# Expert bias rows in the MoE loop: three rotating SBUF buffers with one load semaphore each, zeroed in stages and loaded earlier

A Trainium2 kernel in raw Bass, reviewed for correctness before it was run.

## The reference

~~~python
import jax, jax.numpy as jnp
from jax import lax
import numpy as np
D_MODEL = 1024
BATCH = 1
SEQ = 256
DEPTH = 1
CHUNK = 64
ROPE_THETA = 10000.0
NORM_EPS = 1e-6
MLA_HEADS = 8
MLA_Q_LORA = 384
MLA_KV_LORA = 256
MLA_NOPE = 128
MLA_ROPE = 64
MLA_V = 128
MLA_QK = MLA_NOPE + MLA_ROPE
MLA_Q_BLOCK = 128
DSA_HEADS = 8
DSA_HEAD_DIM = 128
IDX_HEADS = 8
IDX_HEAD_DIM = 64
IDX_ROPE = 32
DSA_TOPK_MAX = 256
DSA_Q_BLOCK = 16
N_BRANCHES = 2
IN_SPLIT_SIZES = (
    MLA_Q_LORA,
    MLA_KV_LORA,
    MLA_ROPE,
    3 * DSA_HEADS * DSA_HEAD_DIM,
    IDX_HEADS * IDX_HEAD_DIM,
    IDX_HEAD_DIM,
    IDX_HEADS,
    N_BRANCHES * D_MODEL,
)
D_IN = (MLA_Q_LORA + MLA_KV_LORA + MLA_ROPE + 3 * DSA_HEADS * DSA_HEAD_DIM
        + IDX_HEADS * IDX_HEAD_DIM + IDX_HEAD_DIM + IDX_HEADS + N_BRANCHES * D_MODEL)
N_EXPERTS = 32
MOE_TOP_K = 4
D_EXPERT = 1024
SWIGLU_LIMIT = 7.0
SWIGLU_ALPHA = 1.702
MOE_BLOCK = 128
kernel_name = "hybrid_mla_dsa_gated_moe_block"
def rms_norm(x, g):
    xf = x.astype(jnp.float32)
    y = xf * lax.rsqrt(jnp.mean(xf * xf, axis=-1, keepdims=True) + NORM_EPS)
    return (y * g.astype(jnp.float32)).astype(x.dtype)
def rope(x, pos, rot_dim):
    half = rot_dim // 2
    inv_freq = ROPE_THETA ** (-jnp.arange(half, dtype=jnp.float32) / half)
    ang = pos.astype(jnp.float32)[:, None] * inv_freq[None, :]
    cos = jnp.cos(ang)[:, None, :].astype(x.dtype)
    sin = jnp.sin(ang)[:, None, :].astype(x.dtype)
    x1, x2, xp = x[..., :half], x[..., half:rot_dim], x[..., rot_dim:]
    return jnp.concatenate([x1 * cos - x2 * sin, x2 * cos + x1 * sin, xp], axis=-1)
def split_cols(proj):
    points, acc = [], 0
    for s in IN_SPLIT_SIZES[:-1]:
        acc += s
        points.append(acc)
    return jnp.split(proj, points, axis=-1)
def mla_attention(c_q, c_kv, k_r, q_lora_g, kv_lora_g, w_uq, w_uk, w_uv, pos):
    B, S, _ = c_q.shape
    cq = rms_norm(c_q, q_lora_g)
    ckv = rms_norm(c_kv, kv_lora_g)
    q = (cq @ w_uq).reshape(B, S, MLA_HEADS, MLA_QK)
    q = jnp.concatenate([q[..., :MLA_NOPE], rope(q[..., MLA_NOPE:], pos, MLA_ROPE)], axis=-1)
    q = q * (MLA_QK ** -0.5)
    k_nope = (ckv @ w_uk).reshape(B, S, MLA_HEADS, MLA_NOPE)
    k_rope = rope(k_r[:, :, None, :], pos, MLA_ROPE)
    k = jnp.concatenate([k_nope, jnp.broadcast_to(k_rope, (B, S, MLA_HEADS, MLA_ROPE))], axis=-1)
    v = (ckv @ w_uv).reshape(B, S, MLA_HEADS, MLA_V)
    key_chunk = pos // CHUNK
    n_blocks = S // MLA_Q_BLOCK
    def block(i):
        q_blk = lax.dynamic_slice_in_dim(q, i * MLA_Q_BLOCK, MLA_Q_BLOCK, axis=1)
        q_chunk = lax.dynamic_slice_in_dim(key_chunk, i * MLA_Q_BLOCK, MLA_Q_BLOCK)
        s = jnp.einsum('bqhd,bkhd->bhqk', q_blk, k).astype(jnp.float32)
        mask = key_chunk[None, :] <= q_chunk[:, None]
        s = jnp.where(mask[None, None], s, -jnp.inf)
        p = jax.nn.softmax(s, axis=-1).astype(v.dtype)
        return jnp.einsum('bhqk,bkhd->bqhd', p, v)
    o = lax.map(block, jnp.arange(n_blocks))
    return o.transpose(1, 0, 2, 3, 4).reshape(B, S, MLA_HEADS * MLA_V)
def dsa_attention(qkv, q_idx, k_idx, w_idx, pos, top_k):
    B, S, _ = qkv.shape
    q, k, v = jnp.split(qkv.reshape(B, S, 3, DSA_HEADS, DSA_HEAD_DIM), 3, axis=2)
    q, k, v = q[:, :, 0], k[:, :, 0], v[:, :, 0]
    q = rope(q, pos, DSA_HEAD_DIM) * (DSA_HEAD_DIM ** -0.5)
    k = rope(k, pos, DSA_HEAD_DIM)
    qi = rope(q_idx.reshape(B, S, IDX_HEADS, IDX_HEAD_DIM), pos, IDX_ROPE) * (IDX_HEAD_DIM ** -0.5)
    ki = rope(k_idx[:, :, None, :], pos, IDX_ROPE)[:, :, 0, :]
    wi = w_idx * (IDX_HEADS ** -0.5)
    key_chunk = pos // CHUNK
    n_blocks = S // DSA_Q_BLOCK
    gather_rows = jax.vmap(lambda kb, ib: kb[ib])
    def block(i):
        start = i * DSA_Q_BLOCK
        qi_b = lax.dynamic_slice_in_dim(qi, start, DSA_Q_BLOCK, axis=1)
        wi_b = lax.dynamic_slice_in_dim(wi, start, DSA_Q_BLOCK, axis=1)
        q_b = lax.dynamic_slice_in_dim(q, start, DSA_Q_BLOCK, axis=1)
        q_chunk = lax.dynamic_slice_in_dim(key_chunk, start, DSA_Q_BLOCK)
        raw = jnp.einsum('bqhd,bsd->bqhs', qi_b, ki)
        score = jnp.einsum('bqh,bqhs->bqs', wi_b, jax.nn.relu(raw)).astype(jnp.float32)
        admissible = key_chunk[None, :] <= q_chunk[:, None]
        score = jnp.where(admissible[None], score, -jnp.inf)
        _, sel = lax.top_k(score, top_k)
        valid = (sel // CHUNK) <= q_chunk[None, :, None]
        k_sel = gather_rows(k, sel)
        v_sel = gather_rows(v, sel)
        s = jnp.einsum('bqhd,bqkhd->bqhk', q_b, k_sel).astype(jnp.float32)
        s = jnp.where(valid[:, :, None, :], s, -jnp.inf)
        p = jax.nn.softmax(s, axis=-1).astype(v.dtype)
        return jnp.einsum('bqhk,bqkhd->bqhd', p, v_sel)
    o = lax.map(block, jnp.arange(n_blocks))
    return o.transpose(1, 0, 2, 3, 4).reshape(B, S, DSA_HEADS * DSA_HEAD_DIM)
def moe_ffn(xn, w_router, b_router, w_gate_up, b_gate_up, w_down, b_down):
    B, S, D = xn.shape
    T = B * S
    xt = xn.reshape(T, D)
    logits = (xt @ w_router + b_router).astype(jnp.float32)
    top_vals, top_idx = lax.top_k(logits, MOE_TOP_K)
    gates = jax.nn.softmax(top_vals, axis=-1)
    A = T * MOE_TOP_K
    e_flat = top_idx.reshape(A)
    tok_flat = jnp.arange(A, dtype=jnp.int32) // MOE_TOP_K
    g_flat = gates.reshape(A)
    order = jnp.argsort(e_flat)
    e_s, tok_s, g_s = e_flat[order], tok_flat[order], g_flat[order]
    counts = jax.ops.segment_sum(jnp.ones((A,), jnp.int32), e_flat, num_segments=N_EXPERTS)
    offsets = jnp.cumsum(counts) - counts
    padded = ((counts + MOE_BLOCK - 1) // MOE_BLOCK) * MOE_BLOCK
    pad_end = jnp.cumsum(padded)
    pad_off = pad_end - padded
    dest = pad_off[e_s] + jnp.arange(A, dtype=jnp.int32) - offsets[e_s]
    P = A + N_EXPERTS * MOE_BLOCK
    n_blocks = P // MOE_BLOCK
    tok_buf = jnp.full((P,), T, jnp.int32).at[dest].set(tok_s)
    g_buf = jnp.zeros((P,), jnp.float32).at[dest].set(g_s)
    blk_start = jnp.arange(n_blocks, dtype=jnp.int32) * MOE_BLOCK
    blk_expert = jnp.minimum(jnp.searchsorted(pad_end, blk_start, side='right'), N_EXPERTS - 1)
    x_pad = jnp.concatenate([xt, jnp.zeros((1, D), xt.dtype)], axis=0)
    def expert_block(args):
        toks, e = args
        xb = x_pad[toks]
        h = xb @ w_gate_up[e] + b_gate_up[e]
        gate = jnp.minimum(h[:, :D_EXPERT], SWIGLU_LIMIT)
        lin = jnp.clip(h[:, D_EXPERT:], -SWIGLU_LIMIT, SWIGLU_LIMIT)
        glu = gate * jax.nn.sigmoid(SWIGLU_ALPHA * gate)
        return ((lin + 1.0) * glu) @ w_down[e] + b_down[e]
    y = lax.map(expert_block, (tok_buf.reshape(n_blocks, MOE_BLOCK), blk_expert))
    y = y.reshape(P, D) * g_buf[:, None].astype(y.dtype)
    out = jnp.zeros((T + 1, D), y.dtype).at[tok_buf].add(y)[:T]
    return out.reshape(B, S, D)
def setup_inputs(seed: int = 0) -> dict:
    key = jax.random.key(seed)
    ks = jax.random.split(key, 20)
    def w(k, shape, fan_in):
        return jax.random.normal(k, shape, jnp.float32) * (fan_in ** -0.5)
    def gain(k, shape):
        return 1.0 + 0.05 * jax.random.normal(k, shape, jnp.float32)
    def bias(k, shape, scale=0.01):
        return scale * jax.random.normal(k, shape, jnp.float32)
    L = DEPTH
    return {
        "x": jax.random.normal(ks[0], (BATCH, SEQ, D_MODEL), jnp.float32),
        "norm_attn_g": gain(ks[1], (L, D_MODEL)),
        "w_in": w(ks[2], (L, D_MODEL, D_IN), D_MODEL),
        "q_lora_g": gain(ks[3], (L, MLA_Q_LORA)),
        "kv_lora_g": gain(ks[4], (L, MLA_KV_LORA)),
        "w_uq": w(ks[5], (L, MLA_Q_LORA, MLA_HEADS * MLA_QK), MLA_Q_LORA),
        "w_uk": w(ks[6], (L, MLA_KV_LORA, MLA_HEADS * MLA_NOPE), MLA_KV_LORA),
        "w_uv": w(ks[7], (L, MLA_KV_LORA, MLA_HEADS * MLA_V), MLA_KV_LORA),
        "w_o_mla": w(ks[8], (L, MLA_HEADS * MLA_V, D_MODEL), MLA_HEADS * MLA_V),
        "w_o_dsa": w(ks[9], (L, DSA_HEADS * DSA_HEAD_DIM, D_MODEL), DSA_HEADS * DSA_HEAD_DIM),
        "b_gate": bias(ks[10], (L, N_BRANCHES * D_MODEL), 0.1),
        "w_out": w(ks[11], (L, D_MODEL, D_MODEL), D_MODEL),
        "norm_ffn_g": gain(ks[12], (L, D_MODEL)),
        "w_router": w(ks[13], (L, D_MODEL, N_EXPERTS), D_MODEL),
        "b_router": bias(ks[14], (L, N_EXPERTS)),
        "w_gate_up": w(ks[15], (L, N_EXPERTS, D_MODEL, 2 * D_EXPERT), D_MODEL),
        "b_gate_up": bias(ks[16], (L, N_EXPERTS, 2 * D_EXPERT)),
        "w_down": w(ks[17], (L, N_EXPERTS, D_EXPERT, D_MODEL), D_EXPERT),
        "b_down": bias(ks[18], (L, N_EXPERTS, D_MODEL)),
        "norm_final_g": gain(ks[19], (D_MODEL,)),
    }
def reference(x, norm_attn_g, w_in, q_lora_g, kv_lora_g, w_uq, w_uk, w_uv, w_o_mla, w_o_dsa,
              b_gate, w_out, norm_ffn_g, w_router, b_router, w_gate_up, b_gate_up, w_down,
              b_down, norm_final_g):
    B, S, D = x.shape
    pos = jnp.arange(S, dtype=jnp.int32)
    top_k = min(DSA_TOPK_MAX, S // 4)
    for l in range(DEPTH):
        h = rms_norm(x, norm_attn_g[l])
        proj = h @ w_in[l]
        c_q, c_kv, k_r, qkv, q_idx, k_idx, w_idx, gate_cols = split_cols(proj)
        y_a = mla_attention(c_q, c_kv, k_r, q_lora_g[l], kv_lora_g[l],
                            w_uq[l], w_uk[l], w_uv[l], pos) @ w_o_mla[l]
        y_b = dsa_attention(qkv, q_idx, k_idx, w_idx, pos, top_k) @ w_o_dsa[l]
        g = jax.nn.sigmoid(gate_cols + b_gate[l]).reshape(B, S, N_BRANCHES, D)
        merged = g[:, :, 0, :] * y_a + g[:, :, 1, :] * y_b
        x = x + merged @ w_out[l]
        hn = rms_norm(x, norm_ffn_g[l])
        x = x + moe_ffn(hn, w_router[l], b_router[l], w_gate_up[l], b_gate_up[l],
                        w_down[l], b_down[l])
    return rms_norm(x, norm_final_g)
_drawn_inputs = setup_inputs
def setup_inputs(seed=0):
    import zlib
    import numpy as np
    out = dict(_drawn_inputs(seed))
    spreads = {}
    factors = {'q_lora_g': 2.893, 'b_gate_up': 8.0, 'b_down': 8.0}
    for name, (base, spread) in spreads.items():
        noise = np.random.default_rng([zlib.crc32(name.encode()), seed]).standard_normal(out[name].shape)
        drawn = base * np.exp(spread * noise) if base else spread * noise
        out[name] = __import__('jax').numpy.asarray(drawn.astype(out[name].dtype))
    for name, factor in factors.items():
        out[name] = (out[name] * factor).astype(out[name].dtype)
    return out
~~~

## The kernel before

This version passed the check below.

Parts that the change does not touch are left out, as marked.

~~~python
import concourse.bass as bass
from concourse import mybir
from contextlib import ExitStack
D_MODEL = 1024
SEQ = 256
CHUNK = 64
NORM_EPS = 1e-6
ROPE_THETA = 10000.0
HEADS = 8
HD = 128
Q_LORA = 384
KV_LORA = 256
MLA_ROPE = 64
MLA_QK = HD + MLA_ROPE
IDX_HEADS = 8
IDX_DIM = 64
IDX_ROPE = 32
TOP_K = SEQ // 4
N_EXPERTS = 32
MOE_TOP_K = 4
D_EXPERT = 1024
SWIGLU_LIMIT = 7.0
SWIGLU_ALPHA = 1.702
P = 128
T = SEQ // P
KD = D_MODEL // P
COLS = 512
W_LAT = Q_LORA + KV_LORA + MLA_ROPE
W_IDX = IDX_HEADS * IDX_DIM + IDX_DIM + IDX_HEADS
C_QKV = W_LAT
C_IDX = C_QKV + 3 * HEADS * HD
C_GATE = C_IDX + W_IDX
D_IN = C_GATE + 2 * D_MODEL
LATC = W_LAT // 2
IDXC = W_IDX // 2
SLOTS = 64
ASSIGNED = SEQ * MOE_TOP_K
MAX_EXTRA = (ASSIGNED - 1) // SLOTS
EXTRA_COLS = 16
assert MAX_EXTRA < EXTRA_COLS
MASKED = -(2.0 ** 100)
TAKEN = -(2.0 ** 127)
RING = 6
RINGW = 4096
CONST = {}
# ... lines 46 to 52 left out
CONST_W = _at
def hybrid_block_kernel(nc, x, norm_attn_g, w_in, q_lora_g, kv_lora_g, w_uq, w_uk, w_uv, w_o_mla, w_o_dsa,
# ... lines 55 to 58 left out
    ALU = mybir.AluOpType
    ACT = mybir.ActivationFunctionType
    AX = mybir.AxisListType.X
# ... lines 62 to 72 left out
    dn_v = w_down.rearrange("a e (h p k) n -> (a e) h p k n", h=2, k=4)
    bgu_v = b_gate_up.rearrange("a e (n c) -> (a e) n c", c=COLS)
    bdn_v = b_down.rearrange("a e n -> (a e) n")
    READER = {"lat0": "lat01", "lat1": "lat11", "idx0": "idx01", "idx1": "idx11", "uqn": "qn3", "uqr": "qr1",
              "ukv": "vm11"}
    READER.update({f"qkv{c}": (f"qk{c}1" if c < 4 else f"v{c - 4}1") for c in range(6)})
    READER.update({f"gate{c}": f"gate{c}1" for c in range(4)})
    READER.update({f"{u}{c}": f"{n}{c}1" for u, n in (("oa", "ya"), ("ob", "yb"), ("wo", "xo")) for c in range(2)})
    UNITS = list(READER)
    DMAS = {"uqn": 3, "uqr": 3, "ukv": 2}
    NU = len(UNITS)
    loaded = [0] * RING
    UNIT = {}
    for n, name in enumerate(UNITS):
        s = n % RING
        loaded[s] += 16 * DMAS.get(name, 1)
        UNIT[name] = (s, loaded[s], UNITS[n - RING] if n >= RING else None)
    LOADS, PLACES, PERIOD = 6, 9, 3
    GU_LOADS = 4
    freed = [(NU + j) % RING for j in range(RING)]
    SPARE_A, SPARE_B, SPARE_C = RING, RING + 1, RING + 2
    ORDER = [SPARE_A, SPARE_B] + freed + [SPARE_C]
    LAST_FRONT = {s: READER[UNITS[NU - RING + j]] for j, s in enumerate(freed)}
# ... lines 96 to 103 left out
    QK = [(c, t) for c in range(4) for t in range(T)]
# ... lines 105 to 109 left out
    NH = 2 * HEADS
    BETWEEN = {1 + 2 * n: ("v", n // T, n % T) for n in range(2 * T)}
# ... lines 112 to 117 left out
    for t in range(T):
        tiles += [f"mT{t}{q}" for q in range(2)] + [f"xo{c}{t}" for c in range(2)]
        if t == T - 1:
            tiles[-1:-1] = ["nT00", "nT01"]
    tiles += ["logits", "nT10", "nT11", "rank", "count", "gT"]
    NBANK = 8
    ROUTING = {"logits": 7, "nT10": 4, "nT11": 5, "rank": 5, "count": 4, "gT": 6}
    TILE, USES = {}, [0] * NBANK
# ... lines 126 to 129 left out
    with ExitStack() as ctx:
        def sb(name, cols, parts=P, dt=fp32):
            return ctx.enter_context(nc.sbuf_tensor(name, [parts, cols], dt))
        def sem(name):
            return ctx.enter_context(nc.semaphore(name))
# ... lines 135 to 144 left out
        mem_lt = sb("mem_lt", 1280)
        roped = sb("roped", 3 * COLS)
        rot_a = sb("rot_a", COLS)
        rot_b = sb("rot_b", COLS)
        att = sb("att", 7 * 3 * P)
        kr_pad = sb("kr_pad", T * 3 * MLA_ROPE)
        ki_pad = sb("ki_pad", T * 3 * IDX_DIM)
# ... lines 152 to 157 left out
        N_ATT, N_LAT, N_FFN, N_OUT = 0, T, 3 * T, 4 * T
# ... lines 159 to 161 left out
        table_i = sb("table_i", 2 * EXTRA_COLS, 1, i32)
        def const(name, t=None):
            a, w = CONST[name]
            if t is None:
                return cst[:, a:a + w]
            w //= T
            return cst[:, a + t * w:a + (t + 1) * w]
        ident = const("ident")
        X = resid[:, :].rearrange("p (t d) -> p t d", t=T)
        HT = hT_m[:, :].rearrange("p (k n) -> p k n", k=KD)
        H = mem_q[:, :].rearrange("p (t d) -> p t d", t=T)
        QI = mem_q[:, 0:1024].rearrange("p (g n) -> p g n", g=4)
        QT = mem_q[:, :].rearrange("p (h n) -> p h n", h=HEADS)
        IDX = mem_k[:, 0:T * W_IDX].rearrange("p (t d) -> p t d", t=T)
        KI = mem_k[:, 1280:1280 + 2 * SEQ].rearrange("p (e n) -> p e n", e=2)
        KT = mem_k[:, :].rearrange("p (h n) -> p h n", h=HEADS)
        gain_ffn = mem_k[:, 0:D_MODEL]
        gain_out = mem_lt[:, 0:D_MODEL]
        LAT = mem_v[:, 0:T * W_LAT].rearrange("p (t d) -> p t d", t=T)
        VD = mem_v[:, :].rearrange("p (t d) -> p t d", t=T)
        MG = VD
        HN = VD
        QN = mem_qn[:, :].rearrange("p (h n) -> p h n", h=HEADS)
        lora_gain = mem_qr[:, 0:Q_LORA + KV_LORA]
        QR = mem_qr[:, :].rearrange("p (g n) -> p g n", g=4)
        gain_attn = mem_kv[:, 0:D_MODEL]
        KN = mem_kv[:, 0:2048].rearrange("p (h n) -> p h n", h=HEADS)
        VM = mem_kv[:, 2048:4096].rearrange("p (t d) -> p t d", t=T)
        G = mem_kv[:, :].rearrange("p (t d) -> p t d", t=T)
        gate_bias = [mem_qr[:, 0:COLS], mem_qr[:, COLS:2 * COLS], mem_lt[:, 0:COLS], mem_lt[:, COLS:2 * COLS]]
        LT = mem_lt[:, :].rearrange("p (k n) -> p k n", k=5)
        KR = krT[:, :].rearrange("p (e n) -> p e n", e=2)
        S = [att[:, 3 * P * b:3 * P * (b + 1)] for b in range(2)]
        PR = [att[:, 3 * P * (2 + b):3 * P * (3 + b)] for b in range(3)]
        PT = [att[:, 3 * P * (5 + b):3 * P * (6 + b)] for b in range(2)]
        RELU = [att[:, COLS * b:COLS * (b + 1)] for b in range(2)]
        q_rot = [att[:, COLS * (2 + t):COLS * (3 + t)] for t in range(T)]
        w_rt = att[:, 0:KD * N_EXPERTS].rearrange("p (k n) -> p k n", k=KD)
        b_rt = att[:, KD * N_EXPERTS:(KD + 1) * N_EXPERTS]
        XG = att[:, 512:1024]
        XGT = att[:, 1024:1536].rearrange("p (k s) -> p k s", k=4)
        GC = att[:, 1536:2048]
        AC = att[:, 2048:2560]
        junk = att[:, 1536:2560]
        SG = roped[:, 0:512]
        Y_0 = roped[:, 0:512]
        ACT_T = roped[:, 512:1024].rearrange("p (k s) -> p k s", k=4)
        BIAS = roped[:, 1024:1536]
        Y = rot_b[:, :]
        PGT = mem_qr[:, 0:512].rearrange("p (h n) -> p h n", h=2)
        GP = mem_qr[:, 512:640].rearrange("p (t s) -> p t s", t=T)
        PG = mem_qr[:, 640:1024].rearrange("p (t s) -> p t s", t=T)
        place = [(r[:, 0:RINGW // 2], r[:, RINGW // 2:RINGW]) for r in ring]
        place += [(mem_kv[:, 0:2048], mem_kv[:, 2048:4096]), (mem_q[:, :], mem_qn[:, :]), (hT_m[:, :], mem_k[:, :])]
        whole = [r[:, :] for r in ring] + [mem_kv[:, :], None, None]
        def by_te(ap):
            return ap.rearrange("p (t e) -> p t e", t=T)
        TE = T * N_EXPERTS
        LGE, CH, GT_, R1, DX, IX, U2, VG = [krT[:, n * TE:(n + 1) * TE] for n in range(8)]
        _r = [0]
        def small(cols):
            _r[0] += cols
            return score[:, _r[0] - cols:_r[0]]
        LPAD, LREP = [small(T * (N_EXPERTS + MOE_TOP_K)) for _ in range(2)]
        REP = small(T * 8)
        nmx, gs, grs, W1, GW = [small(T) for _ in range(5)]
        NB, EXTRA_END, EXTRA_AT = [small(N_EXPERTS) for _ in range(3)]
        assert _r[0] <= 3 * P
        ET = GC
        ER = sel_mask[:, 0:EXTRA_COLS + 1]
        LGE3, CH3, GT3, R13, DX3, LPAD3, LREP3, REP3 = [by_te(a) for a in (LGE, CH, GT_, R1, DX, LPAD, LREP, REP)]
        LG3 = LPAD3[:, :, 0:N_EXPERTS]
        kr_pad3 = kr_pad[:, :].rearrange("p (t d) -> p t d", t=T)
        ki_pad3 = ki_pad[:, :].rearrange("p (t d) -> p t d", t=T)
        bank = [ctx.enter_context(nc.psum_tensor(f"bank{b}", [P, COLS], fp32)) for b in range(NBANK)]
        BG, BL, BY, BM = bank[4], bank[5], bank[6], bank[7]
        def ps(name):
            return bank[TILE[name][0]]
        unit_loaded = [sem(f"unit_loaded{s}") for s in range(RING)]
        load_used = [sem(f"load_used{j}") for j in range(LOADS)]
        psum_full = [sem(f"psum_full{b}") for b in range(NBANK)]
        psum_emptied = [sem(f"psum_emptied{b}") for b in range(NBANK)]
        const_in = sem("const_in")
        ident_in = sem("ident_in")
        x_in = [sem(f"x_in{t}") for t in range(T)]
        gain_in = sem("gain_in")
        lora_in = sem("lora_in")
        gate_bias_in = sem("gate_bias_in")
        router_in = sem("router_in")
        out_gain_in = sem("out_gain_in")
        b_down_in = sem("b_down_in")
        bias_in = sem("bias_in")
        squares = sem("squares")
        means = sem("means")
        roots = sem("roots")
        rstd_ready = sem("rstd_ready")
        h_ready = sem("h_ready")
        lat_ready = sem("lat_ready")
        idx_roped = sem("idx_roped")
        kr_roped = sem("kr_roped")
        tok_roped = sem("tok_roped")
        relu_used = sem("relu_used")
        masked = sem("masked")
        exped = sem("exped")
        normed = sem("normed")
        gate_sig = sem("gate_sig")
        merged = sem("merged")
        resid_done = sem("resid_done")
        hf_ready = sem("hf_ready")
        hn_ready = sem("hn_ready")
        logits_in = sem("logits_in")
        router_exp = sem("router_exp")
        chosen = sem("chosen")
        table = sem("table")
        gates_in = sem("gates_in")
        pads_zero = sem("pads_zero")
        zeroed = sem("zeroed")
        dve_step = sem("dve_step")
        p_ready = sem("p_ready")
# ... lines 281 to 284 left out
        xgT_sb = sem("xgT_sb")
        bias_used = sem("bias_used")
        h_done = sem("h_done")
        clipped = sem("clipped")
# ... lines 289 to 313 left out
        def loads_landed(m, r, j):
            n = LOADS * r + j
            s = ORDER[n % PLACES]
            each = 16 if whole[s] is not None else 32
            before = loaded[s] if s < RING else 0
            return s, before + each * (n // PLACES + 1) + each * 2 * m
        def over_extra(eng, prepare, item, n_extra):
# ... lines 321 to 325 left out
        def over_extra_by_period(eng, prepare, item, n_extra):
            m0, r0 = divmod(N_EXPERTS, PERIOD)
            with eng.If(n_extra > 0):
                prepare()
                with eng.Fori(0, MAX_EXTRA // PERIOD) as g:
                    for k in range(PERIOD):
                        dm, r = divmod(r0 + k, PERIOD)
                        with eng.If(g * PERIOD + k < n_extra):
                            item(g + (m0 + dm), r, g * PERIOD + k)
        def load_n_extra(eng):
            eng.wait_ge(table, 1)
# ... lines 337 to 339 left out
        def tok(t):
            return slice(t * P, (t + 1) * P)
        @block.sync
        def _(sp):
            def load(name, parts):
                slot, _, before = UNIT[name]
                if before:
                    wait_full(sp, READER[before])
                for dst, src in parts(ring[slot]):
                    sp.dma_start(dst, src).then_inc(unit_loaded[slot], 16)
            def cols(view, a, n, k):
                return lambda r: [(r[:, 0:k * n].rearrange("p (k n) -> p k n", k=k), view[:, :, a:a + n])]
            for t in range(T):
                sp.dma_start(X[:, t, :], x_v[:, t, :]).then_inc(x_in[t], 16)
            for c in range(2):
                load(f"lat{c}", cols(w_in_v, c * LATC, LATC, KD))
# ... lines 356 to 359 left out
            load("uqr", lambda r: [(r[:, k * 512:(k + 1) * 512].rearrange("p (h c) -> p h c", c=MLA_ROPE),
                                    uq_v[:, k, :, HD:MLA_QK]) for k in range(3)])
            load("ukv", lambda r: [(r[:, v * 2048:(v + 1) * 2048].rearrange("p (k n) -> p k n", k=2), w)
                                   for v, w in enumerate((uk_v, uv_v))])
            for c in range(6):
                load(f"qkv{c}", cols(w_in_v, C_QKV + c * COLS, COLS, KD))
            for c in range(4):
                load(f"gate{c}", cols(w_in_v, C_GATE + c * COLS, COLS, KD))
            for n, v in (("oa", oa_v), ("ob", ob_v), ("wo", wo_v)):
                for c in range(2):
                    load(f"{n}{c}", cols(v, c * COLS, COLS, KD))
            def item_load(r, j, e):
                s = ORDER[(LOADS * r + j) % PLACES]
                if j < GU_LOADS:
                    src, k = gu_v[e, j // 2, :, 2 * (j % 2):2 * (j % 2) + 2, :], 2
                else:
                    src, k = dn_v[e, j - GU_LOADS, :, :, :], 4
                src = src.rearrange("e p k n -> p (e k) n")
                if whole[s] is not None:
                    sp.dma_start(whole[s].rearrange("p (k n) -> p k n", k=k), src).then_inc(place_loaded[s], 16)
                else:
                    for h in range(2):
                        sp.dma_start(place[s][h].rearrange("p (k n) -> p k n", k=k // 2),
                                     src[:, h * k // 2:(h + 1) * k // 2, :]).then_inc(place_loaded[s], 16)
            def bias_load(e):
                sp.dma_start(BIAS[0:4, :], bgu_v[e, :, :].rearrange("e n c -> (e n) c")).then_inc(bias_in, 16)
            for n in range(PLACES):
                if ORDER[n] < RING:
                    wait_full(sp, LAST_FRONT[ORDER[n]])
                elif ORDER[n] == SPARE_C:
                    wait_full(sp, "logits")
                    sp.wait_ge(hf_ready, 2 * T)
                else:
                    wait_sb(sp, f"yb1{T - 1}")
                if n == LOADS:
                    sp.wait_ge(zeroed, 3)
                    bias_load(slice(0, 1))
                i, j = divmod(n, LOADS)
                item_load(i, j, slice(i, i + 1))
            def item(i, r, e, first=0):
                for j in range(first, LOADS):
                    if j == 0:
                        sp.wait_ge(h_done, i - 1)
                    elif j == 1:
                        sp.wait_ge(load_used[4], i - 1)
                    elif j == 2:
                        sp.wait_ge(y_ps, i - 1)
                    else:
                        sp.wait_ge(load_used[j - 3], i)
                    if j == 3:
                        sp.wait_ge(bias_used, i)
                        bias_load(e)
                    item_load(r, j, e)
            item(1, 1, slice(1, 2), 3)
            item(2, 2, slice(2, 3))
            with sp.Fori(1, N_EXPERTS // PERIOD) as m:
                for r in range(PERIOD):
                    item(m * PERIOD + r, r, bass.ds(m * PERIOD + r, 1))
            for i in range(N_EXPERTS - N_EXPERTS % PERIOD, N_EXPERTS):
                item(i, i % PERIOD, slice(i, i + 1))
            def extra(m, r, q):
                e = sp.value_load(table_i[0:1, bass.ds(q, 1)], min_val=0, max_val=N_EXPERTS - 1)
                item(q + N_EXPERTS, r, bass.ds(e, 1))
            over_extra_by_period(sp, lambda: None, extra, load_n_extra(sp))
            for t in range(T):
                sp.wait_ge(out_ready, t + 1)
                sp.dma_start(out_v[:, t, :], X[:, t, :]).then_inc(stored, 16)
            sp.wait_ge(stored, 16 * T)
        @block.gpsimd
        def _(pool):
            nc.gpsimd.memset(kr_pad[:, :], 0.0).then_inc(pads_zero, 1)
            nc.gpsimd.memset(ki_pad[:, :], 0.0).then_inc(pads_zero, 1)
            wait_sb(pool, f"yb1{T - 1}")
            nc.gpsimd.memset(BIAS[:, :], 0.0).then_inc(zeroed, 1)
            nc.gpsimd.memset(PG[:, :, :], 0.0).then_inc(zeroed, 1)
            nc.gpsimd.memset(Y_0, 0.0).then_inc(zeroed, 1)
            pool.wait_ge(zeroed, 3)
            for h in range(2):
                pool.dma_start(Y_0[SLOTS * h:SLOTS * h + N_EXPERTS, :], bdn_v[:, h * COLS:(h + 1) * COLS])\
                    .then_inc(b_down_in, 16)
            pool.wait_ge(b_down_in, 32)
        @block.scalar
        def _(act):
            act.dma_start(gain_attn, row(norm_attn_g)).then_inc(gain_in, 16)
            act.dma_start(cst[:, 0:P], consts[:, 0:P]).then_inc(ident_in, 16)
            act.dma_start(cst[:, P:CONST_W], consts[:, P:CONST_W]).then_inc(const_in, 16)
            act.dma_start(lora_gain[:, 0:Q_LORA], row(q_lora_g)).then_inc(lora_in, 16)
            act.dma_start(lora_gain[:, Q_LORA:Q_LORA + KV_LORA], row(kv_lora_g)).then_inc(lora_in, 16)
            n_squares = [0]
            def square(dst, src, junk):
                if n_squares[0]:
                    act.wait_ge(squares, n_squares[0])
                nc.scalar.activation(junk, src, ACT.Square, accum_out=dst).then_inc(squares, 1)
                n_squares[0] += 1
            def roots_of(n, a, b):
                act.wait_ge(means, n)
                nc.scalar.activation(root[:, a:b], msq[:, a:b], ACT.Sqrt).then_inc(roots, 1)
            def evacuate(name, dst, src, scale=None):
                wait_full(act, name)
                if scale is None:
                    ins = nc.scalar.activation(dst, src, ACT.Copy)
                else:
                    ins = nc.scalar.activation(dst, src, ACT.Identity, scale=scale)
                ins.then_inc(emptied(name), 1)
            def blocks(name, k=4):
# ... lines 465 to 479 left out
            for t in range(T):
                a = N_LAT + t
                square(ssq[:, a:a + 1], LAT[:, t, 0:Q_LORA], att[:, 0:Q_LORA])
                square(ssq[:, a + T:a + T + 1], LAT[:, t, Q_LORA:Q_LORA + KV_LORA], att[:, 0:KV_LORA])
            roots_of(2, N_LAT, N_LAT + 2 * T)
            for c in range(2):
# ... lines 486 to 516 left out
            for s in range(NH + 2):
# ... lines 518 to 524 left out
                if s >= 2:
                    evacuate(f"pT{s - 2}", PT[s % 2], ps(f"pT{s - 2}")[:, 0:3 * P])
                if s in BETWEEN and BETWEEN[s][0] == "v":
                    _, c, t = BETWEEN[s]
                    evacuate(f"v{c}{t}", VD[:, t, c * COLS:(c + 1) * COLS], ps(f"v{c}{t}")[:, :], att_scale(t))
# ... lines 530 to 579 left out
            over_extra(act, lambda: gathered(N_EXPERTS), lambda q: item(q + N_EXPERTS), load_n_extra(act))
            nc.scalar.activation(root[:, N_ATT:N_ATT + 1], const("ones")[:, 0:1], ACT.Sqrt)
            for t in range(T):
                act.wait_ge(resid_done, 2 * t + 2)
# ... lines 584 to 587 left out
        def _(pe):
# ... lines 589 to 681 left out
            for n in range(len(QK) + 1):
# ... lines 683 to 687 left out
                if n:
                    pe.wait_ge(tok_roped, T + n)
                    a = COLS * ((n + 1) % 3)
                    transposes("qkT%d%d" % QK[n - 1], [roped[:, a + g * P:a + (g + 1) * P] for g in range(4)])
            wait_sb(pe, "qkT%d%d" % QK[-1])
            for s in range(NH + 3):
                if s < NH:
                    h = s % HEADS
                    o = claim(f"s{s}")
                    for t in range(T):
                        w = P * (t + 1)
                        ot = o[:, t * P:t * P + w]
                        if s < HEADS:
                            nc.tensor.matmul(ot, QN[:, h, tok(t)], KN[:, h, 0:w], start=True, stop=False)
                            last = nc.tensor.matmul(ot, QR[:, h // 2, tok(t)], KR[:, h % 2, 0:w], start=False, stop=True)
                        else:
                            last = nc.tensor.matmul(ot, QT[:, h, tok(t)], KT[:, h, 0:w], start=True, stop=True)
                    last.then_inc(full(f"s{s}"), 1)
# ... lines 706 to 708 left out
                if s >= 3:
                    h = (s - 3) % HEADS
                    v = (VM if s - 3 < HEADS else VD)
                    if s - 3 == HEADS:
                        wait_sb(pe, "v11")
# ... lines 714 to 719 left out
                if s in BETWEEN:
                    kind, c, t = BETWEEN[s]
                    one(kind, f"qkv{4 + c}" if kind == "v" else f"gate{c}", c, t, HT)
            for h in range(NH):
                wait_sb(pe, f"o{h}")
# ... lines 725 to 728 left out
            for t in range(T):
                pe.wait_ge(merged, 2 * t + 2)
                turned("mT", MG, t)
                turned_in("mT", t)
# ... lines 733 to 738 left out
            pe.wait_ge(router_in, 32)
            o = claim("logits")
            for t in range(T):
                for k in range(KD):
# ... lines 743 to 747 left out
                    last = nc.tensor.matmul(o[:, t * N_EXPERTS:(t + 1) * N_EXPERTS], HT[:, k, tok(t)], w_rt[:, k, :],
                                            start=(k == 0), stop=(k == KD - 1))
            last.then_inc(full("logits"), 1)
            pe.wait_ge(chosen, 1)
            o = claim("rank")
            for t in range(T):
                ot = o[:, t * N_EXPERTS:(t + 1) * N_EXPERTS]
                for b in range(t + 1):
                    last = nc.tensor.matmul(ot, const("ones") if b < t else const("before"), CH3[:, b, :],
                                            start=(b == 0), stop=(b == t))
            last.then_inc(full("rank"), 1)
            o = claim("count")
            product(o[:, 0:N_EXPERTS], lambda b: const("ones"), lambda b: CH3[:, b, :], T).then_inc(full("count"), 1)
            def gates_turned(o):
                for h in range(2):
                    for t in range(T):
                        a = SLOTS * (1 - h)
                        last = nc.tensor.transpose(o[:, (T * h + t) * P:(T * h + t + 1) * P], PG[:, t, a:a + P], ident)
                return last
            def gather(item):
                pe.wait_ge(p_ready, item + 1)
                for t in range(T):
                    for h in range(2):
                        last = nc.tensor.matmul(BM[SLOTS * h:SLOTS * (h + 1), :], GP[:, t, :],
                                                HN[:, t, h * COLS:(h + 1) * COLS], start=(t == 0), stop=(t == T - 1))
                last.then_inc(xg_ps, 1)
# ... lines 774 to 780 left out
            def scatter(start=False, stop=False):
                for t in range(T):
                    for h in range(2):
                        ins = nc.tensor.matmul(bank[2 * t + h][:, :], PGT[:, h, tok(t)], Y, start=start, stop=stop)
                    if stop:
                        ins.then_inc(acc_done, 1)
            wait_sb(pe, "logits")
            pe.wait_ge(hn_ready, T)
            gather(0)
            pe.wait_ge(gates_in, 1)
            gates_turned(claim("gT")).then_inc(full("gT"), 1)
            turn_rows(0)
            for b in range(6):
                pe.wait_ge(psum_emptied[b], USES[b])
            def scatter_last(i):
                pe.wait_ge(y_sb, i + 1)
                pe.wait_ge(pgT_sb, i + 1)
                scatter(start=isinstance(i, int) and i == 0)
                pe.wait_ge(pg_ready, i + 1)
                gates_turned(BY).then_inc(pgT_ps, 1)
            def item(m, r, last=False):
                i = m * PERIOD + r
                def landed(j):
                    s, value = loads_landed(m, r, j)
                    pe.wait_ge(place_loaded[s], value)
                    return place[s]
                pe.wait_ge(xgT_sb, i + 1)
                for j in range(GU_LOADS):
                    if j == GU_LOADS - 1:
                        pe.wait_ge(bias_in, i * 16 + 16)
                        for n in range(4):
                            ins = nc.tensor.matmul((BG, BL)[n // 2][SLOTS * (n % 2):SLOTS * (n % 2 + 1), :],
                                                   const("row_of")[:, n * SLOTS:(n + 1) * SLOTS], BIAS,
                                                   start=False, stop=False)
                        ins.then_inc(bias_used, 1)
                    w = landed(j)
                    for k in range(2):
                        lhs = XGT[:, 2 * (j % 2) + k, SLOTS * (j // 2):SLOTS * (j // 2 + 1)]
                        for n in range(4):
                            ins = nc.tensor.matmul((BG, BL)[n // 2][SLOTS * (n % 2):SLOTS * (n % 2 + 1), :], lhs,
                                                   w[k][:, n * COLS:(n + 1) * COLS], start=(j == 0 and k == 0),
                                                   stop=(j == GU_LOADS - 1 and k == 1))
                    ins.then_inc(load_used[j] if j < GU_LOADS - 1 else h_done, 1)
                    if last and j == 1:
                        scatter_last(i)
                if not last:
                    scatter_last(i)
                    gather(i + 1)
                    turn_rows(i + 1)
                pe.wait_ge(act_ready, i + 1)
                rows = AC.rearrange("p (c k) -> p k c", k=4)
                for k in range(4):
                    ins = nc.tensor.transpose(BM[:, k * P:(k + 1) * P], rows[:, k, :], ident)
                ins.then_inc(actT_ps, 1)
                pe.wait_ge(actT_sb, i + 1)
                if last:
                    pe.wait_ge(pgT_sb, i + 2)
                else:
                    pe.wait_ge(xgT_sb, i + 2)
                for h in range(2):
                    w = landed(GU_LOADS + h)
                    for k in range(4):
                        for n in range(2):
                            ins = nc.tensor.matmul(BY[SLOTS * n:SLOTS * (n + 1), :],
                                                    ACT_T[:, k, SLOTS * h:SLOTS * (h + 1)],
                                                    w[k // 2][:, (k % 2) * D_MODEL + n * COLS:(k % 2) * D_MODEL + (n + 1) * COLS],
                                                    start=(h == 0 and k == 0), stop=(h == 1 and k == 3))
                    ins.then_inc(load_used[GU_LOADS] if h == 0 else y_ps, 1)
            for r in range(PERIOD):
                item(0, r)
            with pe.Fori(1, N_EXPERTS // PERIOD) as m:
                for r in range(PERIOD):
                    item(m, r)
            for i in range(N_EXPERTS - N_EXPERTS % PERIOD, N_EXPERTS):
                item(i // PERIOD, i % PERIOD, last=(i == N_EXPERTS - 1))
            n_extra = load_n_extra(pe)
            def prepare():
# ... lines 858 to 865 left out
        def _(dve):
# ... lines 867 to 880 left out
            def rotate(dst, src, cos, sin, groups, half, freed=None, done=None, scale=1.0):
                w = 2 * half
                a = rot_a[:, 0:groups * w].rearrange("p (g d) -> p g d", g=groups)
                b = rot_b[:, 0:groups * w].rearrange("p (g d) -> p g d", g=groups)
                c = cos.unsqueeze(1).to_broadcast([P, groups, w])
                s = sin.unsqueeze(1).to_broadcast([P, groups, w])
                lo, hi = slice(0, half), slice(half, w)
                nc.vector.scalar_tensor_tensor(a, src, scale, c, ALU.mult, ALU.mult)
                nc.vector.scalar_tensor_tensor(b[:, :, lo], src[:, :, hi], scale, s[:, :, lo], ALU.mult, ALU.mult)
                ins = nc.vector.scalar_tensor_tensor(b[:, :, hi], src[:, :, lo], scale, s[:, :, hi], ALU.mult, ALU.mult)
                if freed:
                    ins.then_inc(freed[0], 1)
                    dve.wait_ge(*freed)
                else:
                    step(ins)
                ins = nc.vector.tensor_tensor(dst, a, b, ALU.add)
                if done:
                    ins.then_inc(done[0], 1)
                    dve.wait_ge(*done)
                else:
                    step(ins)
            def freed_at(name):
# ... lines 903 to 916 left out
            for t in range(T):
                rotate(kr_pad3[:, t, MLA_ROPE:2 * MLA_ROPE].unsqueeze(1), LAT[:, t, W_LAT - MLA_ROPE:W_LAT].unsqueeze(1),
                       const("cos_m", t), const("sin_m", t), 1, MLA_ROPE // 2, done=(kr_roped, t + 1))
            dve.wait_ge(pads_zero, 2)
            for c in range(2):
                for t in range(T):
                    wait_sb(dve, f"idx{c}{t}")
            for t in range(T):
                kq = ki_pad3[:, t, IDX_DIM:2 * IDX_DIM].unsqueeze(1)
                ki = IDX[:, t, IDX_HEADS * IDX_DIM:(IDX_HEADS + 1) * IDX_DIM].unsqueeze(1)
                rotate(kq[:, :, 0:IDX_ROPE], ki[:, :, 0:IDX_ROPE], const("cos_i", t), const("sin_i", t), 1, IDX_ROPE // 2)
                nc.vector.tensor_copy(kq[:, :, IDX_ROPE:IDX_DIM], ki[:, :, IDX_ROPE:IDX_DIM])
                qd = roped[:, t * COLS:(t + 1) * COLS].rearrange("p (h d) -> p h d", d=IDX_DIM)
                qi = IDX[:, t, 0:IDX_HEADS * IDX_DIM].rearrange("p (h d) -> p h d", d=IDX_DIM)
                nc.vector.tensor_copy(qd[:, :, IDX_ROPE:IDX_DIM], qi[:, :, IDX_ROPE:IDX_DIM])
                nc.vector.tensor_scalar(wi[:, t * IDX_HEADS:(t + 1) * IDX_HEADS], IDX[:, t, (IDX_HEADS + 1) * IDX_DIM:W_IDX],
                                        IDX_HEADS ** -0.5, None, ALU.mult)
                rotate(qd[:, :, 0:IDX_ROPE], qi[:, :, 0:IDX_ROPE], const("cos_i", t), const("sin_i", t), IDX_HEADS,
                       IDX_ROPE // 2, done=(idx_roped, t + 1))
            for t in range(T):
                n = f"qr{t}"
                wait_full(dve, n)
                rotate(q_rot[t].rearrange("p (h d) -> p h d", d=MLA_ROPE),
                       ps(n)[:, :].rearrange("p (h d) -> p h d", d=MLA_ROPE), const("cos_m", t), const("sin_m", t),
                       HEADS, MLA_ROPE // 2, freed_at(n), (tok_roped, t + 1))
            for t in range(T):
                keys = P * (t + 1)
                sc = score[:, t * P:t * P + keys]
                for g in range(4):
                    u = 4 * t + g
                    wait_sb(dve, f"raw{t}{g}")
                    for e in range(2):
                        r = RELU[u % 2][:, e * keys:(e + 1) * keys]
                        w = wi[:, t * IDX_HEADS + 2 * g + e:t * IDX_HEADS + 2 * g + e + 1]
                        if g == 0 and e == 0:
                            ins = nc.vector.tensor_scalar(sc, r, w, None, ALU.mult)
                        else:
                            ins = nc.vector.scalar_tensor_tensor(sc, r, w, sc, ALU.mult, ALU.add)
                        if e == 0:
# ... lines 956 to 967 left out
            for n, (c, t) in enumerate(QK):
                name = f"qk{c}{t}"
                if n:
                    wait_full(dve, "qkT%d%d" % QK[n - 3] if n >= 3 else f"qiT{n - 1}")
                wait_full(dve, name)
                a = COLS * ((n + 2) % 3)
# ... lines 974 to 1013 left out
            for t in range(T):
# ... lines 1015 to 1020 left out
                for c in range(2):
# ... lines 1022 to 1028 left out
                    dve.wait_ge(*freed_at(f"ya{c}{t}"))
                    nc.vector.tensor_tensor(m, m, rot_a[:, :], ALU.add).then_inc(merged, 1)
                    dve.wait_ge(merged, 2 * t + c + 1)
            dve.wait_ge(gain_in, 32)
            for t in range(T):
# ... lines 1034 to 1042 left out
            nc.vector.memset(LPAD3[:, :, N_EXPERTS:], TAKEN)
            wait_full(dve, "logits")
            for t in range(T):
                ins = nc.vector.scalar_tensor_tensor(LG3[:, t, :], ps("logits")[:, t * N_EXPERTS:(t + 1) * N_EXPERTS],
                                                     rstd[:, N_FFN + t:N_FFN + t + 1], b_rt, ALU.mult, ALU.add)
            ins.then_inc(emptied("logits"), 1)
            dve.wait_ge(*freed_at("logits"))
            for t in range(T):
                ins = nc.vector.max(REP3[:, t, :], LG3[:, t, :])
# ... lines 1052 to 1076 left out
            step(ins)
            dve.wait_ge(zeroed, 2)
            nc.vector.tensor_copy(PG[:, :, SLOTS:SLOTS + N_EXPERTS], GT3).then_inc(gates_in, 1)
            def gated(item, done):
                for t in range(T):
# ... lines 1082 to 1087 left out
            step(nc.vector.scalar_tensor_tensor(NB, cnt, 2 * SLOTS + 0.5, NB, ALU.is_gt, ALU.add))
            nc.vector.scalar_tensor_tensor(NB, cnt, 3 * SLOTS + 0.5, NB, ALU.is_gt, ALU.add).then_inc(emptied("count"), 1)
            dve.wait_ge(*freed_at("count"))
            wait_full(dve, "gT")
# ... lines 1092 to 1106 left out
            EXTRA_STEPS = 4
# ... lines 1108 to 1172 left out
def constants(np):
# ... lines 1174 to 1189 left out
    c["slot_no"] = np.tile(np.arange(1, SLOTS + 1), (P, 1))
    c["extra_base"] = np.tile(np.arange(EXTRA_COLS) * SLOTS, (P, 1))
    c["extra_no"] = np.tile(np.arange(EXTRA_COLS), (P, 1))
    c["row_of"] = (q == np.arange(4 * SLOTS)[None] // SLOTS) * 1.0
    return np.ascontiguousarray(np.concatenate([c[n] for n in CONST], 1).astype(np.float32))
_INS = ['x', 'norm_attn_g', 'w_in', 'q_lora_g', 'kv_lora_g', 'w_uq', 'w_uk', 'w_uv', 'w_o_mla', 'w_o_dsa',
        'b_gate', 'w_out', 'norm_ffn_g', 'w_router', 'b_router', 'w_gate_up', 'b_gate_up', 'w_down',
        'b_down', 'norm_final_g']
def kernel(**inputs):
# ... lines 1199 to 1204 left out
    for name in _INS:
        a = _np.ascontiguousarray(inputs[name])
        arrays[f"in_{name}"] = a
        args.append(nc.dram_tensor(f"in_{name}", a.shape, _mybir.dt.from_np(a.dtype), kind="ExternalInput").ap())
    a = constants(_np)
    arrays["in_consts"] = a
    args.append(nc.dram_tensor("in_consts", a.shape, _mybir.dt.from_np(a.dtype), kind="ExternalInput").ap())
    o = nc.dram_tensor("out_0", (1, SEQ, D_MODEL), _mybir.dt.float32, kind="ExternalOutput").ap()
# ... lines 1213 to 1215 left out
~~~

## The change

The gate/up bias of each expert used to go through a single `BIAS` buffer, so the load for one item had to wait until the previous item's bias matmuls had finished. The change gives `BIAS` three buffers, indexed by the item's position `r` in the period, with one `bias_in` semaphore per buffer. The sync engine can then issue the load earlier, before the weight-place wait at `j == 3`. The two new buffers reuse `rot_a` and the router part of `att`, and GpSimd zeroes each one once its earlier user is finished.

~~~diff
--- before.py
+++ after.py
@@ -205,9 +205,9 @@
         junk = att[:, 1536:2560]
         SG = roped[:, 0:512]
         Y_0 = roped[:, 0:512]
         ACT_T = roped[:, 512:1024].rearrange("p (k s) -> p k s", k=4)
-        BIAS = roped[:, 1024:1536]
+        BIAS = [roped[:, 1024:1536], rot_a[:, :], att[:, 0:512]]
         Y = rot_b[:, :]
         PGT = mem_qr[:, 0:512].rearrange("p (h n) -> p h n", h=2)
         GP = mem_qr[:, 512:640].rearrange("p (t s) -> p t s", t=T)
         PG = mem_qr[:, 640:1024].rearrange("p (t s) -> p t s", t=T)
@@ -249,9 +249,9 @@
         gate_bias_in = sem("gate_bias_in")
         router_in = sem("router_in")
         out_gain_in = sem("out_gain_in")
         b_down_in = sem("b_down_in")
-        bias_in = sem("bias_in")
+        bias_in = [sem(f"bias_in{r}") for r in range(3)]
         squares = sem("squares")
         means = sem("means")
         roots = sem("roots")
         rstd_ready = sem("rstd_ready")
@@ -380,10 +380,10 @@
                 else:
                     for h in range(2):
                         sp.dma_start(place[s][h].rearrange("p (k n) -> p k n", k=k // 2),
                                      src[:, h * k // 2:(h + 1) * k // 2, :]).then_inc(place_loaded[s], 16)
-            def bias_load(e):
-                sp.dma_start(BIAS[0:4, :], bgu_v[e, :, :].rearrange("e n c -> (e n) c")).then_inc(bias_in, 16)
+            def bias_load(r, e):
+                sp.dma_start(BIAS[r][0:4, :], bgu_v[e, :, :].rearrange("e n c -> (e n) c")).then_inc(bias_in[r], 16)
             for n in range(PLACES):
                 if ORDER[n] < RING:
                     wait_full(sp, LAST_FRONT[ORDER[n]])
                 elif ORDER[n] == SPARE_C:
@@ -392,24 +392,27 @@
                 else:
                     wait_sb(sp, f"yb1{T - 1}")
                 if n == LOADS:
                     sp.wait_ge(zeroed, 3)
-                    bias_load(slice(0, 1))
+                    bias_load(0, slice(0, 1))
                 i, j = divmod(n, LOADS)
                 item_load(i, j, slice(i, i + 1))
             def item(i, r, e, first=0):
                 for j in range(first, LOADS):
+                    if j == 3:
+                        if isinstance(i, int) and i < PERIOD:
+                            sp.wait_ge(zeroed, i + 3)
+                        else:
+                            sp.wait_ge(bias_used, i - 2)
+                        bias_load(r, e)
                     if j == 0:
                         sp.wait_ge(h_done, i - 1)
                     elif j == 1:
                         sp.wait_ge(load_used[4], i - 1)
                     elif j == 2:
                         sp.wait_ge(y_ps, i - 1)
                     else:
                         sp.wait_ge(load_used[j - 3], i)
-                    if j == 3:
-                        sp.wait_ge(bias_used, i)
-                        bias_load(e)
                     item_load(r, j, e)
             item(1, 1, slice(1, 2), 3)
             item(2, 2, slice(2, 3))
             with sp.Fori(1, N_EXPERTS // PERIOD) as m:
@@ -429,15 +432,19 @@
         def _(pool):
             nc.gpsimd.memset(kr_pad[:, :], 0.0).then_inc(pads_zero, 1)
             nc.gpsimd.memset(ki_pad[:, :], 0.0).then_inc(pads_zero, 1)
             wait_sb(pool, f"yb1{T - 1}")
-            nc.gpsimd.memset(BIAS[:, :], 0.0).then_inc(zeroed, 1)
+            nc.gpsimd.memset(BIAS[0], 0.0).then_inc(zeroed, 1)
             nc.gpsimd.memset(PG[:, :, :], 0.0).then_inc(zeroed, 1)
             nc.gpsimd.memset(Y_0, 0.0).then_inc(zeroed, 1)
             pool.wait_ge(zeroed, 3)
             for h in range(2):
                 pool.dma_start(Y_0[SLOTS * h:SLOTS * h + N_EXPERTS, :], bdn_v[:, h * COLS:(h + 1) * COLS])\
                     .then_inc(b_down_in, 16)
+            pool.wait_ge(merged, 2 * T)
+            nc.gpsimd.memset(BIAS[1], 0.0).then_inc(zeroed, 1)
+            wait_sb(pool, "logits")
+            nc.gpsimd.memset(BIAS[2], 0.0).then_inc(zeroed, 1)
             pool.wait_ge(b_down_in, 32)
         @block.scalar
         def _(act):
             act.dma_start(gain_attn, row(norm_attn_g)).then_inc(gain_in, 16)
@@ -806,12 +813,12 @@
                     return place[s]
                 pe.wait_ge(xgT_sb, i + 1)
                 for j in range(GU_LOADS):
                     if j == GU_LOADS - 1:
-                        pe.wait_ge(bias_in, i * 16 + 16)
+                        pe.wait_ge(bias_in[r], m * 16 + 16)
                         for n in range(4):
                             ins = nc.tensor.matmul((BG, BL)[n // 2][SLOTS * (n % 2):SLOTS * (n % 2 + 1), :],
-                                                   const("row_of")[:, n * SLOTS:(n + 1) * SLOTS], BIAS,
+                                                   const("row_of")[:, n * SLOTS:(n + 1) * SLOTS], BIAS[r],
                                                    start=False, stop=False)
                         ins.then_inc(bias_used, 1)
                     w = landed(j)
                     for k in range(2):
~~~

## The check

The check is the build for the chip, then a run in the instruction-level simulator with its race detector on. The run must end, and the outputs must be finite and agree with the reference within bounds. The ways it can end:

A. it passes
B. a data race: two accesses to the same memory (SBUF, PSUM or DRAM) that nothing orders, a PSUM bank conflict among them
C. a semaphore race: a wait that different increments can meet, or an increment or clear that is not ordered with a wait and can change what the wait sees
D. deadlock or hang: instructions wait on each other for ever, whether the build finds the cycle, the simulator stops, or the run times out
E. NaN or inf turns up in an output or on the way
F. wrong values: finite, but they differ from the reference by more than the check allows
G. a read of memory that was never written or still holds another tile's data, or an access out of bounds
H. the build refuses the kernel: no space, an operand or instruction that the hardware rules do not allow, or a check of the builder such as low-precision accumulation
I. the chip stops the program with an error

## The review, before the run

**Reuse of the new buffers (least trusted).** `BIAS[1]` is `rot_a`.
- Its last visible use is `nc.vector.tensor_tensor(m, m, rot_a[:, :], ALU.add).then_inc(merged, 1)`.
- That runs once per (t, c), so `merged` ends at 4. GpSimd waits `merged, 2 * T` = 4 before its memset, so every read of `rot_a` in the merge, and every earlier `rotate`, has finished.
- The FFN aliases are named near the top, and only `rot_b` appears there, as `Y`. A use of `rot_a` in the lines left out would break this, and that is the remaining doubt.

`BIAS[2]` is `att[:, 0:512]`.
- It covers `w_rt` (0:256) and `b_rt` (256:288). `XG` starts at 512, so there is no overlap with the FFN tiles.
- PE reads `w_rt` for the logits. DVE reads `b_rt` in the `scalar_tensor_tensor` pair whose last instruction increments `emptied("logits")`.
- `wait_sb(pool, "logits")` therefore follows both readers. The router DMA is ordered too, through PE's `router_in` wait.
- `S`, `RELU` and the early square scratch in this range belong to phases before the logits.

**Zeroing before load.** PE reads all 128 partitions of the buffer, while the DMA fills only rows 0:4.
- `zeroed` now counts BIAS[0], PG, Y_0, BIAS[1], BIAS[2] as 1 to 5.
- Item 0 waits 3, item 1 waits `i + 3` = 4, and item 2 waits 5, so each waits for its own memset.
- All five increments come from GpSimd in order. The old version already relied on that with `dve.wait_ge(zeroed, 2)`.
- PE's wait on `bias_in[r]` follows the DMA, which follows the memset. No unwritten rows are read.

**Overwriting a buffer in use.** Item i reuses the buffer of item i-3.
- That item's bias matmuls raise `bias_used` to i-2, and SP waits `bias_used, i - 2`. In the first `Fori` trip (m=1, r=0) this is 1, which is item 0 finished.
- The static tail i=30, 31 waits 28 and 29. Extras use `q + N_EXPERTS` with the same formula.

**`bias_in[r]` counts.** PE waits `m * 16 + 16`.
- Item 30 is m=10, r=0. Loads 0, 3, …, 30 are eleven, giving 176, which matches.
- The first extra is item 32. `divmod(32, 3)` gives m=10, r=2, and loads 2, 5, …, 32 are also eleven.
- The next extra is m=11, r=0 and waits 192 for the twelfth load.
- Two loads on one semaphore are never in flight together. The next waits for a matmul that itself waited for the previous load. Partial DMA increments from two transfers therefore cannot mix.

**Ordering lost by dropping the old wait.** The old `bias_used >= i` also preceded the weight load at j=3. That load reuses place n-9, which is item i-1's j=0, and `load_used[0] >= i` still covers it. Loads j=4 and 5 wait on `load_used[1]` and `load_used[2]`. Loads j=0 to 2 wait on `h_done`, `load_used[4]` and `y_ps` at i-1. None of them needs the bias wait.

**Deadlock.** SP reaches the wait for 4 after the place loop, which already waits for full logits at SPARE_C. By then `merged` is 4. The wait for 5 needs DVE to empty the logits, and that needs no later SP load. GpSimd's later `b_down_in` wait only ends its program.

**Build.**
- `r` is a Python int on every path, so list indexing works, and `isinstance(i, int)` keeps loop expressions out of the first branch.
- All three views are [128, 512] fp32.
- Two extra semaphores leave the visible total below the 256 the Trainium skill's overview page gives per core, of which some are reserved.

**Numerics.** The matmul order and its start/stop flags are unchanged, with the same bias values.

Chances: A 89%, B 4%, C 2%, D 1%, E 0.5%, F 1.5%, G 1%, H 0.9%, I 0.1%.

Forecast: A

## The result

The version passed the check.

## An earlier try

An earlier version of this change failed with a semaphore race:

~~~text
SemaphoreRace: PE (I-1938) waits for semaphore $138 bias_in >= 16, which can be met by SP (I-114) (incremented it to 16) and also by SP (I-124) (incremented it to 32): on hardware the wait may pass after either.
~~~

From that version to this one:

~~~diff
--- before.py
+++ after.py
@@ -244,19 +244,19 @@
         const_in = sem("const_in")
         ident_in = sem("ident_in")
         x_in = [sem(f"x_in{t}") for t in range(T)]
         gain_in = sem("gain_in")
         lora_in = sem("lora_in")
         gate_bias_in = sem("gate_bias_in")
         router_in = sem("router_in")
         out_gain_in = sem("out_gain_in")
         b_down_in = sem("b_down_in")
-        bias_in = sem("bias_in")
+        bias_in = [sem(f"bias_in{r}") for r in range(3)]
         squares = sem("squares")
         means = sem("means")
         roots = sem("roots")
         rstd_ready = sem("rstd_ready")
         h_ready = sem("h_ready")
         lat_ready = sem("lat_ready")
         idx_roped = sem("idx_roped")
         kr_roped = sem("kr_roped")
         tok_roped = sem("tok_roped")
@@ -376,48 +376,48 @@
                     src, k = dn_v[e, j - GU_LOADS, :, :, :], 4
                 src = src.rearrange("e p k n -> p (e k) n")
                 if whole[s] is not None:
                     sp.dma_start(whole[s].rearrange("p (k n) -> p k n", k=k), src).then_inc(place_loaded[s], 16)
                 else:
                     for h in range(2):
                         sp.dma_start(place[s][h].rearrange("p (k n) -> p k n", k=k // 2),
                                      src[:, h * k // 2:(h + 1) * k // 2, :]).then_inc(place_loaded[s], 16)
             def bias_load(r, e):
-                sp.dma_start(BIAS[r][0:4, :], bgu_v[e, :, :].rearrange("e n c -> (e n) c")).then_inc(bias_in, 16)
+                sp.dma_start(BIAS[r][0:4, :], bgu_v[e, :, :].rearrange("e n c -> (e n) c")).then_inc(bias_in[r], 16)
             for n in range(PLACES):
                 if ORDER[n] < RING:
                     wait_full(sp, LAST_FRONT[ORDER[n]])
                 elif ORDER[n] == SPARE_C:
                     wait_full(sp, "logits")
                     sp.wait_ge(hf_ready, 2 * T)
                 else:
                     wait_sb(sp, f"yb1{T - 1}")
                 if n == LOADS:
                     sp.wait_ge(zeroed, 3)
                     bias_load(0, slice(0, 1))
                 i, j = divmod(n, LOADS)
                 item_load(i, j, slice(i, i + 1))
             def item(i, r, e, first=0):
                 for j in range(first, LOADS):
+                    if j == 3:
+                        if isinstance(i, int) and i < PERIOD:
+                            sp.wait_ge(zeroed, i + 3)
+                        else:
+                            sp.wait_ge(bias_used, i - 2)
+                        bias_load(r, e)
                     if j == 0:
                         sp.wait_ge(h_done, i - 1)
                     elif j == 1:
                         sp.wait_ge(load_used[4], i - 1)
                     elif j == 2:
                         sp.wait_ge(y_ps, i - 1)
                     else:
                         sp.wait_ge(load_used[j - 3], i)
-                    if j == 3:
-                        if isinstance(i, int) and i < PERIOD:
-                            sp.wait_ge(zeroed, i + 3)
-                        else:
-                            sp.wait_ge(bias_used, i - 2)
-                        bias_load(r, e)
                     item_load(r, j, e)
             item(1, 1, slice(1, 2), 3)
             item(2, 2, slice(2, 3))
             with sp.Fori(1, N_EXPERTS // PERIOD) as m:
                 for r in range(PERIOD):
                     item(m * PERIOD + r, r, bass.ds(m * PERIOD + r, 1))
             for i in range(N_EXPERTS - N_EXPERTS % PERIOD, N_EXPERTS):
                 item(i, i % PERIOD, slice(i, i + 1))
             def extra(m, r, q):
@@ -808,19 +808,19 @@
             def item(m, r, last=False):
                 i = m * PERIOD + r
                 def landed(j):
                     s, value = loads_landed(m, r, j)
                     pe.wait_ge(place_loaded[s], value)
                     return place[s]
                 pe.wait_ge(xgT_sb, i + 1)
                 for j in range(GU_LOADS):
                     if j == GU_LOADS - 1:
-                        pe.wait_ge(bias_in, i * 16 + 16)
+                        pe.wait_ge(bias_in[r], m * 16 + 16)
                         for n in range(4):
                             ins = nc.tensor.matmul((BG, BL)[n // 2][SLOTS * (n % 2):SLOTS * (n % 2 + 1), :],
                                                    const("row_of")[:, n * SLOTS:(n + 1) * SLOTS], BIAS[r],
                                                    start=False, stop=False)
                         ins.then_inc(bias_used, 1)
                     w = landed(j)
                     for k in range(2):
                         lhs = XGT[:, 2 * (j % 2) + k, SLOTS * (j // 2):SLOTS * (j // 2 + 1)]
                         for n in range(4):
~~~

## Why

Case A is confirmed by the run. The earlier try shows which place was delicate.

**The load count.** That try had the three buffers but a single `bias_in`. Its load for item 1 followed `sp.wait_ge(load_used[0], i)` with i = 1. PE raises `load_used[0]` after item 0's j = 0 matmuls, but waits for item 0's bias only at `j == GU_LOADS - 1`. Load 1 could therefore run before PE had passed `pe.wait_ge(bias_in, i * 16 + 16)` for i = 0.

This is the reported race: `bias_in >= 16` met by the increment to 16 and also by the one to 32. The Trainium skill's page "DMA: Bandwidth & Descriptors" gives the chip's reason. A later transfer's partial increments can fill the count before an earlier transfer has fully landed.

The version before the change could use one semaphore. Its `sp.wait_ge(bias_used, i)` held each load after the first until the previous item's bias matmuls were done, and those followed PE's wait. The three buffers were meant to remove that ordering, so the count needed splitting too.

Now `bias_in[r]` takes one load per buffer use, and PE waits `m * 16 + 16`. Item 30 is m = 10, r = 0, the eleventh load of buffer 0, so 176. The first extra, item 32, is the eleventh of buffer 2, also 176.

**Two loads on one semaphore.** Items 0 to 2 make the first load of each. From item 3 on, SP waits `sp.wait_ge(bias_used, i - 2)`, raised by item i-3's bias matmuls, which follow PE's wait for the previous load of that buffer.

SP has also already passed `sp.wait_ge(y_ps, i - 1)` at j = 2, so item i-2's down projection is done, and its bias matmuls before that. That covers buffer reuse again, and it means the bias wait cannot block SP for ever.

**Rows PE reads but the load does not write.** The matmul reads the whole of `BIAS[r]`, while the DMA fills rows 0:4. The waits on `zeroed` are 3, 4 and 5 for items 0, 1 and 2, and each count includes the buffer's own memset. Waiting 3 for all three would let load 1 or 2 race its memset, which could wipe the loaded rows (not run).

**Earlier users of the memory.** `pool.wait_ge(merged, 2 * T)` puts the `rot_a` memset after the last merge add. `wait_sb(pool, "logits")` puts the `att[:, 0:512]` memset after PE's reads of `w_rt` and DVE's reads of `b_rt`. Dropping either would leave the memset unordered with those reads (not run).

**A slip in the expected value.** Keeping `i * 16 + 16` on the split semaphores would make item 1 wait for 32 on `bias_in[1]`. The second load of that buffer belongs to item 4, whose j = 2 waits `y_ps` ≥ 3, which needs item 2. PE would stop at item 1 (not run).

**Not settled.** Between the two versions the load also moved ahead of the `load_used` wait. No run of the split without that move is shown, though the move only issues the load sooner and does not explain why the race went away. Later uses of `rot_a` in lines left out are vouched for only by the pass. How many extra items the checked inputs caused is not shown, and no timing is shown, so any gain in speed is open.

## On a chip

The pass leaves open the actual overlap of DMA increments on a chip. The code orders successive loads on each `bias_in[r]` through PE's wait and `bias_used`, which is the ordering that "DMA: Bandwidth & Descriptors" calls for. No chip run is shown, so correctness there rests on the code and that page, and speed there is unknown.

## The review in hindsight

The forecast was right. The deciding step was "Two loads on one semaphore are never in flight together. The next waits for a matmul that itself waited for the previous load." That is the property the earlier try lacked, and the review paired it with the correct totals for item 30 and the first extras.

Two things can be added. The review gave least trust to the reuse of `rot_a` and `att`, where lines left out kept it from a full check, while the failure on record was in the load count.

For buffer reuse it used `bias_used, i - 2`, which was right. Its deadlock paragraph took up the `zeroed` waits but not that one. It did not say that `sp.wait_ge(y_ps, i - 1)` at j = 2 already proves item i-2's bias matmuls finished before SP reaches the bias wait. That line shows that the bias wait cannot block SP for items 3 and up, and it was printed in the code.

## What to carry to other kernels

When a single buffer becomes several so that DMA loads can run ahead, check whether the old wait also kept two loads from being in flight on one semaphore. If it did, give each buffer its own semaphore, recompute the expected value per buffer rather than per item, and confirm that a second load on it follows the consumer's wait for the first and the consumer's reads of that buffer. The run with one `bias_in` failed on exactly this; the run with one per buffer passed.
